# A change to a kernel

A Trainium2 kernel in raw Bass. Each change is traced through the code before it is run; then its result is given, and at the end why.

## The inputs

From the reference program:

~~~python
D_MODEL = 1024
BATCH = 1
SEQ = 256
DEPTH = 1
DEC_BATCH = 8
DEC_SEQ = 1
PAST_LEN = 2048
PAGE_SIZE = 128
GDN_HEADS = 4
GDN_DK = 128
GDN_DV = 128
CONV_WIDTH = 4
GDN_CHUNK = 64
MLA_HEADS = 4
MLA_NOPE = 128
MLA_ROPE = 64
MLA_V = 128
MLA_Q_RANK = 384
MLA_KV_RANK = 256
ROPE_THETA = 10000.0
Q_BLOCK = 128
MLA_SCALE = (MLA_NOPE + MLA_ROPE) ** -0.5
MEM_TOKENS = 256
X_HEADS = 4
X_HEAD_DIM = D_MODEL // X_HEADS
N_EXPERTS = 32
TOP_K = 4
D_FF = D_MODEL
SWIGLU_LIMIT = 7.0
SWIGLU_ALPHA = 1.702
NORM_EPS = 1e-6
GDN_QK_W = GDN_HEADS * GDN_DK
GDN_V_W = GDN_HEADS * GDN_DV
CONV_CH = 2 * GDN_QK_W + GDN_V_W
MLA_OUT_W = MLA_HEADS * MLA_V
MIX_WIDTH = GDN_V_W + MLA_OUT_W
IN_SPLITS = (CONV_CH, GDN_V_W, GDN_HEADS, GDN_HEADS, MLA_Q_RANK, MLA_KV_RANK, MLA_ROPE)
IN_COLS = CONV_CH + GDN_V_W + 2 * GDN_HEADS + MLA_Q_RANK + MLA_KV_RANK + MLA_ROPE
kernel_name = 'hybrid_gdn_mla_xmem_moe_step'
~~~

The reference program's inputs, by name, type and shape:

~~~text
x_prompt: float32 [1, 256, 1024]
x_sample: float32 [8, 1, 1024]
state_gdn: float32 [1, 8, 4, 128, 128]
state_conv: float32 [1, 8, 3, 1536]
cache_latent: float32 [160, 1, 128, 256]
cache_krope: float32 [160, 1, 128, 64]
page_table: int32 [8, 16]
cache_mem_k: float32 [1, 8, 256, 4, 256]
cache_mem_v: float32 [1, 8, 256, 4, 256]
mem_prompt: float32 [1, 256, 1024]
norm_mix: float32 [1, 1024]
w_in: float32 [1, 1024, 2760]
conv_w: float32 [1, 4, 1536]
a_log: float32 [1, 4]
dt_bias: float32 [1, 4]
gdn_norm: float32 [1, 128]
q_norm: float32 [1, 384]
w_uq: float32 [1, 384, 4, 192]
kv_norm: float32 [1, 256]
w_uk: float32 [1, 256, 4, 128]
w_uv: float32 [1, 256, 4, 128]
w_out: float32 [1, 1024, 1024]
norm_x: float32 [1, 1024]
mem_norm: float32 [1, 1024]
w_xq: float32 [1, 1024, 1024]
w_xk: float32 [1, 1024, 1024]
w_xv: float32 [1, 1024, 1024]
w_xo: float32 [1, 1024, 1024]
norm_ffn: float32 [1, 1024]
w_router: float32 [1, 1024, 32]
b_router: float32 [1, 32]
w_e1: float32 [1, 32, 1024, 2048]
b_e1: float32 [1, 32, 2048]
w_e2: float32 [1, 32, 1024, 1024]
b_e2: float32 [1, 32, 1024]
norm_final: float32 [1024]
~~~

## The kernel

This version passes the check below. Parts that the changes do not touch are left out, as marked.

~~~python
import numpy as np
import concourse.bass as bass
from concourse import mybir
F32 = mybir.dt.float32
BF16 = mybir.dt.bfloat16
I32 = mybir.dt.int32
ALU = mybir.AluOpType
ACT = mybir.ActivationFunctionType
AX = mybir.AxisListType.X
P = 128
D = 1024
KD = D // P
SEQ, DEC = 256, 8
TOK = SEQ + DEC
NT = 3
ROWS = (P, P, DEC)
H = 4
# ... lines 18 to 30 left out
MEM = 256
# ... lines 32 to 36 left out
C_ID, C_ONE, C_TRI, C_BLK, C_LVL = 0, 128, 256, 384, 512
# ... lines 38 to 51 left out
V_CONV, V_MIX, V_MEM, V_X, V_FFN, V_Q, V_GDN, V_ALL = 0, 48, 56, 64, 72, 80, 83, 84
# ... lines 53 to 83 left out
        self.sem, self.n = sem, 0
# ... lines 85 to 106 left out
def cols(t):
    return slice(t * P, t * P + ROWS[t])
def build(nc, x_prompt, x_sample, state_gdn, state_conv, cache_latent, cache_krope, page_table,
          cache_mem_k, cache_mem_v, mem_prompt, norm_mix, w_in, conv_w, a_log, dt_bias, gdn_norm,
          q_norm, w_uq, kv_norm, w_uk, w_uv, w_out, norm_x, mem_norm, w_xq, w_xk, w_xv, w_xo,
          norm_ffn, w_router, b_router, w_e1, b_e1, w_e2, b_e2, norm_final, const_f32, const_bf16,
          y_prompt, y_sample, gdn_prompt, conv_prompt, lat_prompt, kr_prompt, memk_prompt,
          memv_prompt, gdn_sample, conv_sample, lat_sample, kr_sample):
    recent = []
    def sem(name, lasting=False):
        s = nc.alloc_semaphore(name)
        if not lasting:
            recent.append(s)
        return s
    def clear_semaphores():
        nc.clear_and_free_semaphores(list(recent))
        nc.all_engine_barrier()
        recent.clear()
# ... lines 125 to 128 left out
    res = keep("res", [P, NT, D])
    xnT = keep("xnT", [P, KD, TOK])
    arena = keep("arena", [P, ARENA])
    small = keep("small", [P, 64])
    ps = nc.alloc_psum_tensor("ps", [P, 8, 512], F32)
    def c_(at, n=P, rows=P):
        return cst[0:rows, at:at + n]
    ident = c_(C_ID)
    dve_chain, act_chain, pool_chain = (Chain(sem(n, True)) for n in ("dve_steps", "act_steps", "pool_steps"))
    stored = sem("outputs_stored", True)
    n_stored = [0]
    def store(eng, dst, src):
        n_stored[0] += 16
        eng.dma_start(dst, src).then_inc(stored, 16)
    const_loaded, ident_loaded, x_loaded, vec_loaded = sem("const_loaded"), sem("ident_loaded"), sem("x_loaded", True), sem("vec_loaded")
# ... lines 144 to 151 left out
    def norm_steps(tag, src, tiles, gain_at, ready, ready_at, at, dst=None, kept=None, banks=range(8)):
        squared, varied, rooted, scaled = (sem(f"{tag}_{n}") for n in ("squared", "varied", "rooted", "scaled"))
        turned, emptied = sem(f"{tag}_turned"), sem(f"{tag}_emptied")
# ... lines 155 to 157 left out
        dst = xnT if dst is None else dst
        n, nb = len(tiles), len(banks)
        def squares(act):
            act.wait_ge(ready, ready_at)
            for t in tiles:
                act_chain.link(act, nc.scalar.activation(junk[0:ROWS[t], :], src[0:ROWS[t], t, :], ACT.Square,
                                                        accum_out=small[0:ROWS[t], t:t + 1]))
            nc.scalar.copy(small[:, 3:4], small[:, 3:4]).then_inc(squared, 1)
            act.wait_ge(varied, 1)
            nc.scalar.activation(small[:, 4:4 + n], small[:, 4:4 + n], ACT.Sqrt).then_inc(rooted, 1)
        def factors(dve):
            dve.wait_ge(squared, 1)
            nc.vector.tensor_scalar(small[:, 4:4 + n], small[:, 0:n], 1.0 / D, EPS, ALU.mult, ALU.add).then_inc(varied, 1)
            dve.wait_ge(rooted, 1)
            dve_chain.link(dve, nc.vector.reciprocal(small[:, 8:8 + n], small[:, 4:4 + n]))
        def scale(dve, i):
            t, place = tiles[i], i % 2 if kept is None else i
            if i >= 2 and kept is None:
                dve.wait_ge(turned, 2 * (i - 1))
            nc.vector.tensor_scalar(xs[0:ROWS[t], place, :], src[0:ROWS[t], t, :], small[0:ROWS[t], 8 + t:9 + t], None, ALU.mult).then_inc(scaled, 1)
        def turn(pe, i):
            r, place = ROWS[tiles[i]], i % 2 if kept is None else i
            pe.wait_ge(scaled, i + 1)
            for j in range(2):
                if 2 * i + j >= nb:
                    pe.wait_ge(emptied, 2 * i + j - nb + 1)
                for k in range(4):
                    last = pe.transpose(ps[:, banks[(2 * i + j) % nb], k * P:k * P + r],
                                        xs[0:r, place, (4 * j + k) * P:(4 * j + k + 1) * P], c_(C_ID, r, r))
                last.then_inc(turned, 1)
        def take_out(dve, i):
            r = ROWS[tiles[i]]
            for j in range(2):
                dve.wait_ge(turned, 2 * i + j + 1)
# ... lines 192 to 200 stand in the diff
                squares(act)
            @block.vector
            def _(dve):
                factors(dve)
                scale(dve, 0)
                for i in range(len(tiles)):
                    if i + 1 < len(tiles):
                        scale(dve, i + 1)
                    take_out(dve, i)
            @block.tensor
            def _(pe):
                for i in range(len(tiles)):
                    turn(pe, i)
# ... lines 214 to 217 left out
    cp = heads.take([P, CB, SEQ + TAPS - 1])
# ... lines 219 to 232 left out
    S = keepers.take([P, H, P])
# ... lines 234 to 246 left out
    knT = brief.take([P, H, SEQ])
# ... lines 248 to 280 left out
    early = res[:, :, :].rearrange("p t n -> p (t n)")
# ... lines 282 to 284 left out
    ml = {n: sem("mla_" + n) for n in ("w_loaded", "uq_loaded", "kvn_loaded", "var", "root", "lat_ready", "kr_ready", "turned",
# ... lines 286 to 311 left out
    ap = {n: sem("att_" + n) for n in ("scored", "max", "exp", "probs", "turned", "pt_ready", "out")}
    def rope(dve, dst, src, tmp, cos, sin):
        half = ROPE // 2
        x1, x2 = (src[..., 0:half], src[..., half:ROPE])
        o1, o2 = (dst[..., 0:half], dst[..., half:ROPE])
# ... lines 317 to 325 left out
    for _ in range(2):
# ... lines 327 to 351 left out
    g1 = {n: sem("gdn_" + n) for n in (
        "squared", "summed", "added", "rooted", "inverted", "neg_abs", "exp", "plus1", "ln", "gates", "sums", "sums_read",
        "exp_sums", "rows_exp", "rows_made", "rows_off", "row_min", "dec_exp", "betas", "betas_read", "turned", "turned_read",
        "products")}
    with nc.Block() as block:
        @block.sync
        def _(sp):
            for t in range(2):
                sp.dma_start(res[:, t, :], x_prompt[0, t * P:(t + 1) * P, :]).then_inc(tile_loaded[t], 16)
            sp.dma_start(res[0:DEC, 2, :], x_sample[:, 0, :]).then_inc(tile_loaded[2], 16)
# ... lines 362 to 383 left out
            sp.wait_ge(stored, n_stored[0])
        @block.gpsimd
        def _(pool):
            pool.wait_ge(ml["idx"], 1)
            pool.wait_ge(rest_proj, 7)
            load_sequence(pool, 0)
        @block.tensor
        def _(pe):
# ... lines 392 to 470 left out
            for t in range(NT):
# ... lines 472 to 478 left out
                pe.transpose(lat_bank(t, 1, 2 * P, r)[0:ROPE], kr[0:r, t, :], i).then_inc(ml["turned"], 1)
# ... lines 480 to 533 left out
            for t in range(2):
# ... lines 535 to 540 left out
                last.then_inc(g1["turned"], 1)
# ... lines 542 to 570 left out
            for h in range(H):
                pe.wait_ge(ap["probs"], h + 1)
                if h == 2:
# ... lines 574 to 576 left out
                    pe.matmul(ps[0:DEC, 3, 0:DEC * H], krT[:, SEQ:TOK], qrp[:, 0, :, 0:H], start=False, stop=True).then_inc(ml["snew"], 1)
# ... lines 578 to 581 left out
                last.then_inc(ap["turned"], 1)
            for h in range(H):
                pe.wait_ge(ap["pt_ready"], h + 1)
# ... lines 585 to 587 left out
                pe.matmul(ps[:, bank, P:SEQ], vtok[:, 1, h * P:(h + 1) * P], pT[:, h, SEQ:384], start=False, stop=True).then_inc(ap["out"], 1)
        @block.vector
        def _(dve):
# ... lines 591 to 684 left out
            for t in range(NT):
                r = ROWS[t]
                dve.wait_ge(ml["turned"], t + 1)
                nc.vector.tensor_tensor(cqT[:, :, cols(t)], lat_out(t, 0, 3, r), rep(vec[:, V_Q:V_Q + 3], [P, 3, r]), ALU.mult)
                nc.vector.tensor_copy(latT[:, :, cols(t)], lat_out(t, 1, 2, r))
                nc.vector.tensor_copy(krT[0:ROPE, cols(t)], lat_bank(t, 1, 2 * P, r)[0:ROPE]).then_inc(ml["moved"], 1)
# ... lines 691 to 743 left out
            for t in range(2):
                dve.wait_ge(g1["turned"], t + 1)
# ... lines 746 to 761 left out
            def scaled(h):
# ... lines 763 to 766 left out
                nc.vector.tensor_scalar(sc[:, h, P:384], sc[:, h, P:384], total[:, 1:2], None, ALU.mult).then_inc(ap["probs"], 1)
# ... lines 768 to 784 left out
        def _(act):
# ... lines 786 to 795 left out
            nc.scalar.activation(small[:, 4:4 + NT], small[:, 0:NT], ACT.Sqrt, scale=1.0 / D, bias=small[:, 48:49]).then_inc(x_rooted, 1)
# ... lines 797 to 799 left out
            for j in range(4):
                last = nc.scalar.activation(rest[0:DEC, 2, QUARTER * j:QUARTER * (j + 1)], ps[32 * j:32 * j + DEC, 7, 0:QUARTER], ACT.Copy,
                                            scale=small[32 * j:32 * j + DEC, 11:12])
            last.then_inc(rest_moved, 1)
            def rest_out(n):
                t, (a, b), bank = REST_ORDER[n]
                act.wait_ge(rest_proj, n + 2)
                nc.scalar.activation(rest[:, t, a:b], ps[:, bank, 0:b - a], ACT.Copy, scale=small[:, 8 + t:9 + t]).then_inc(rest_moved, 1)
# ... lines 808 to 850 left out
            for t in range(NT):
                r = ROWS[t]
                act.wait_ge(ml["qr_turned"], t + 1)
                nc.scalar.copy(qrT[0:ROPE, :, cols(t)], ps[0:ROPE, QR_BANKS[t], :].rearrange("p (h n) -> p h n", h=H)[:, :, 0:r]).then_inc(ml["qr_moved"], 1)
            for h in range(H):
                act.wait_ge(ml["k_made"], h + 1)
                nc.scalar.copy(knT[:, h, :], ps[:, h % 2, 0:SEQ]).then_inc(ml["k_moved"], 1)
# ... lines 858 to 874 left out
            for h in range(H):
                act.wait_ge(ap["turned"], h + 1)
                nc.scalar.copy(pT[:, h, :], ps[:, SC_BANKS[h], 0:384]).then_inc(ap["pt_ready"], 1)
# ... lines 878 to 880 left out
    clear_semaphores()
# ... lines 882 to 884 left out
    def sampled_pe(pe, k):
        b, m = k // 4, k % 4
        def turn(p):
            n, tile = 2 * k + p, 4 * m + 2 * p
            lat, krc = lat_slots[b % NSLOT], kr_slots[b % NSLOT]
            if n > 0:
                pe.wait_ge(sa["even_moved"], n)
            for j in range(2):
                pe.transpose(ps[:, 5, j * P:(j + 1) * P], lat[:, tile, j * P:(j + 1) * P], ident)
            pe.transpose(ps[:, 5, 2 * P:3 * P], krc[:, tile:tile + 2, :].rearrange("p i n -> p (i n)"), ident).then_inc(sa["even_turned"], 1)
            if n > 0:
                pe.wait_ge(sa["odd_moved"], n)
            for j in range(2):
                last = pe.transpose(ps[:, 6, j * P:(j + 1) * P], lat[:, tile + 1, j * P:(j + 1) * P], ident)
            last.then_inc(sa["odd_turned"], 1)
# ... lines 900 to 995 left out
    with nc.Block() as block:
# ... lines 997 to 999 left out
        def _(dve):
            link = lambda ins: dve_chain.link(dve, ins)
            for t in range(2):
                link(nc.vector.tensor_tensor(CT[:, t], LT[:, t], level(0), ALU.mult))
                nc.vector.tensor_tensor(XT[:, t], rep1(ident, [P, H, P]), CT[:, t], ALU.subtract).then_inc(x0, 1)
# ... lines 1005 to 1027 left out
        def _(act):
            for m in range(1, LEVELS):
                for t in range(2):
                    act.wait_ge(y_made, 2 * (m - 1) + t + 1)
                    if m > 1:
                        act.wait_ge(z_made, 2 * (m - 2) + t + 1)
                    nc.scalar.copy(Y[:, t], ps[:, t, :].rearrange("p (h n) -> p h n", h=H)).then_inc(y_moved, 1)
                for after_z in (False, True):
                    for k in level_steps(m, after_z):
                        sampled_act(act, k)
        @block.sync
        def _(sp):
            sp.dma_start(st[:, :, :], state_gdn[0].rearrange("b h k v -> k (b h) v")).then_inc(state_loaded, 16)
        @block.gpsimd
        def _(pool):
            for b in range(1, NSLOT):
                load_sequence(pool, b)
            for k in range(STEP_SCAN):
                sampled_pool(pool, k)
        @block.tensor
        def _(pe):
            for t in range(2):
                pe.wait_ge(x0, t + 1)
                for h in range(H):
                    last = pe.transpose(ps[:, 2 + t, h * P:(h + 1) * P], XT[:, t, h, :], ident)
# ... lines 1053 to 1078 left out
    NC = SEQ // CHUNK
    seen, v_ready, add_made, s_ready, o_made = (sem(n) for n in ("scan_seen", "scan_v_ready", "scan_add_made", "scan_s_ready", "scan_o_made"))
    with nc.Block() as block:
        @block.scalar
        def _(act):
            for k in range(STEP_SCAN, STEP_HEAD):
                sampled_act(act, k)
        @block.gpsimd
        def _(pool):
            for k in range(STEP_SCAN, STEP_HEAD):
                sampled_pool(pool, k)
# ... lines 1090 to 1119 left out
        def _(pe):
            for i in range(NC):
                t, r = i // 2, CHUNK * (i % 2)
                rows = slice(r, r + CHUNK)
                if i > 0:
                    pe.wait_ge(s_ready, i)
                    for h in range(H):
                        last = pe.matmul(ps[rows, 0, h * P:(h + 1) * P], wT[:, t, h, rows], S[:, h, :], start=True, stop=True)
                    last.then_inc(seen, 1)
                    for h in range(H):
                        pe.matmul(ps[rows, 2 + t, h * P:(h + 1) * P], qTe[:, t, h, rows], S[:, h, :], start=True, stop=True)
                for k in chunk_steps(i, 0):
                    sampled_pe(pe, k)
                pe.wait_ge(v_ready, i + 1)
                for h in range(H):
                    last = pe.matmul(ps[:, 1, h * P:(h + 1) * P], kd[rows, t, h, :], vnew[rows, t, h, :], start=True, stop=True)
                last.then_inc(add_made, 1)
                for k in chunk_steps(i, 1):
                    sampled_pe(pe, k)
            pe.wait_ge(s_ready, NC)
            for t in range(2):
                for h in range(H):
                    last = pe.matmul(ps[:, t, h * P:(h + 1) * P], iT[:, t, h, :], vnew[:, t, h, :], start=True, stop=True)
                last.then_inc(o_made, 1)
    AT_WK, AT_MEMT, AT_MV, AT_WOUT, AT_WV, AT_WXQ, AT_WXO = 0, 8192, 10240, 12288, 20480, 28672, 36864
    AT_QX, AT_MKT = AT_WOUT + 3 * D, AT_WOUT + 3 * D + KD * TOK
# ... lines 1146 to 1153 stand in the diff
    gn = {n: sem("gnorm_" + n) for n in ("sig", "var", "root", "ready", "turned")}
    place = Arena(arena, AT_HEADS)
    osq, sig = place.take([P, NT * H, P]), place.take([P, NT, H * P])
    o3 = otok[:, :, :, :].rearrange("p t h n -> p (t h) n")
    sm = {n: sem("smp_" + n) for n in ("padded", "seen", "read", "outer", "updated")}
    with nc.Block() as block:
        @block.sync
        def _(sp):
            for half in range(2):
                load_w_out(sp, half)
# ... lines 1164 to 1170 stand in the diff
        def _(act):
            sampled_act(act, STEP_HEAD)
            act.wait_ge(sm["seen"], 1)
            nc.scalar.activation(sig, rest[:, :, Z0:Z0 + H * P], ACT.Sigmoid).then_inc(gn["sig"], 1)
            sampled_act(act, STEP_HEAD + 1)
            for h in range(H):
                for k in head_steps(h):
                    sampled_act(act, k)
                if h == 2:
                    act.wait_ge(gn["var"], 1)
                    nc.scalar.activation(gw[:, 1, :], gw[:, 1, :], ACT.Sqrt).then_inc(gn["root"], 1)
        @block.gpsimd
        def _(pool):
            for k in range(STEP_HEAD, STEPS):
                sampled_pool(pool, k)
        @block.vector
        def _(dve):
            link = lambda ins: dve_chain.link(dve, ins)
            q_s, k_s = (qkv[:, i * H:(i + 1) * H, SEQ:TOK] for i in range(2))
# ... lines 1190 to 1233 left out
            for t in range(NT):
                dve.wait_ge(gn["turned"], t + 1)
                nc.vector.tensor_scalar(yT[:, 0:H, cols(t)], ps[:, t, :].rearrange("p (h n) -> p h n", h=H)[:, :, 0:ROWS[t]],
                                        vec[:, V_GDN:V_GDN + 1], None, ALU.mult)
        @block.tensor
        def _(pe):
            pe.wait_ge(sm["padded"], 1)
            for i, a in ((1, 0), (2, P)):
                for h in range(H):
                    pe.matmul(ps[32 * h:32 * h + DEC, 1, a:a + P], qkv[:, i * H + h, SEQ:TOK], ident, start=True, stop=True, tile_position=(0, 32 * h))
# ... lines 1244 to 1265 left out
            for t in range(NT):
# ... lines 1267 to 1270 left out
                last.then_inc(gn["turned"], 1)
    clear_semaphores()
    jn = {n: sem("join_" + n) for n in ("turned", "max", "exp", "coef", "coef_turned", "ready", "summed", "out_ready", "out", "y")}
# ... lines 1274 to 1282 left out
    def join_products(pe, stage):
        if stage == 0:
            pe.transpose(ps[0:DEC, 7, 0:P], lmax, ident)
            pe.transpose(ps[0:DEC, 7, P:2 * P], lsum, ident).then_inc(jn["turned"], 1)
# ... lines 1287 to 1306 left out
    def join_exps(act):
        act.wait_ge(jn["max"], 1)
        nc.scalar.activation(part, part, ACT.Exp, scale=MLA_SCALE)
        nc.scalar.activation(own, own, ACT.Exp, scale=MLA_SCALE).then_inc(jn["exp"], 1)
    def join_weights(dve):
# ... lines 1312 to 1314 left out
        dve.wait_ge(jn["turned"], 1)
# ... lines 1316 to 1336 left out
    def join_out(dve):
        dve.wait_ge(jn["out"], 1)
        nc.vector.tensor_copy(yT[:, H:2 * H, SEQ:TOK], ps[:, 7, 0:H * DEC].rearrange("p (h b) -> p h b", h=H)).then_inc(jn["y"], 1)
    def no_more(engine, stage=None):
        pass
    def add_projection(tag, src, w, loaded, at, sync, vector, tensor=no_more, scalar=no_more):
        made = sem(f"{tag}_made")
        with nc.Block() as block:
            @block.sync
            def _(sp):
                sync(sp)
            @block.scalar
            def _(act):
                scalar(act)
            @block.tensor
            def _(pe):
                tensor(pe, 0)
                pe.wait_ge(loaded, at)
                for t in range(2):
                    for n in range(2):
                        for k in range(KD):
                            last = pe.matmul(ps[:, 2 * t + n, :], src[:, k, cols(t)], w[:, k, n * 512:(n + 1) * 512],
                                             start=(k == 0), stop=(k == KD - 1))
                        last.then_inc(made, 1)
                        tensor(pe, 2 * t + n + 1)
                for k in range(KD):
                    for j in range(4):
                        last = pe.matmul(ps[32 * j:32 * j + DEC, 4, 0:D // 4], src[:, k, cols(2)], w[:, k, j * D // 4:(j + 1) * D // 4],
                                         start=(k == 0), stop=(k == KD - 1), tile_position=(0, 32 * j))
                last.then_inc(made, 1)
            @block.vector
            def _(dve):
                vector(dve, 0)
                dve.wait_ge(x_loaded, 32)
                for t in range(2):
                    for n in range(2):
                        dve.wait_ge(made, 2 * t + n + 1)
                        r = res[:, t, n * 512:(n + 1) * 512]
                        nc.vector.tensor_tensor(r, r, ps[:, 2 * t + n, :], ALU.add)
                        vector(dve, 2 * t + n + 1)
                dve.wait_ge(made, 5)
                for j in range(4):
                    r = res[0:DEC, 2, j * D // 4:(j + 1) * D // 4]
                    nc.vector.tensor_tensor(r, r, ps[32 * j:32 * j + DEC, 4, 0:D // 4], ALU.add)
    states_stored = n_stored[0]
    def load_cross_weights(sp):
        sp.wait_ge(jn["summed"], 1)
# ... lines 1384 to 1394 stand in the diff
    def tensor_beside_mix(pe, stage):
        if stage < 4:
            join_products(pe, stage)
        if stage in (2, 3):
            turn(pe, stage - 2)
        if stage == 4:
            pe.wait_ge(jn["y"], 1)
    def vector_beside_mix(dve, stage):
        if stage == 0:
            join_weights(dve)
            factors(dve)
            scale(dve, 0)
            scale(dve, 1)
            join_sum(dve)
        if stage == 2:
            take_out(dve, 0)
            join_out(dve)
        if stage == 4:
            take_out(dve, 1)
    add_projection("mix_out", yT, wout, wout_loaded, 32, load_cross_weights, vector_beside_mix, tensor_beside_mix, scalar_beside_mix)
    mk = Arena(arena, AT_QX).take([P, 2, D])
    mkT = Arena(arena, AT_MKT).take([P, KD, MEM])
    mv = Arena(arena, AT_MV).take([P, 2, D])
    qxT = Arena(arena, AT_QX).take([P, KD, TOK])
    oxT = xnT
    G = 4
    Kx = Arena(arena, AT_WK).take([P, G, 2, D])
# ... lines 1422 to 1481 stand in the diff
    full = [sem(f"ring{s}_full", True) for s in range(RING)]
    free = [sem(f"ring{s}_free", True) for s in range(RING)]
    FILLS = 24
    def fill(sp, n, e):
        s, x = n % RING, n % 2
        if n < 16:
            k = n // 2
            src = w_e1[0, bass.ds(e + x, 1), k * P:(k + 1) * P, :].rearrange("a p n -> (a p) n")
            sp.dma_start(ring[s], src).then_inc(full[s], 16)
        else:
            k = 2 * ((n - 16) // 2)
            src = w_e2[0, bass.ds(e + x, 1), k * P:(k + 2) * P, :].rearrange("a (k p) n -> p (a k) n", p=P)
            sp.dma_start(ring[s].rearrange("p (k n) -> p k n", k=2), src).then_inc(full[s], 16)
    after_wxq = Arena(arena, AT_WXQ)
# ... lines 1496 to 1540 stand in the diff
                for i in (2 * h, 2 * h + 1):
                    last = nc.scalar.activation(scx[:, i, :], ps[:, 4 + h, (i % 2) * MEM:(i % 2 + 1) * MEM], ACT.Exp,
                                                bias=small[:, 30 + i:31 + i], scale=X_SCALE, accum_out=small[:, 38 + i:39 + i])
                last.then_inc(cx["exp"], 1)
# ... lines 1545 to 1555 stand in the diff
                    negative_max(h + 1)
                dve.wait_ge(cx["exp"], h + 1)
# ... lines 1558 to 1569 stand in the diff
    MAXR = -(-TOK // SLOTS)
    PAIRS = NE // 2
    QROWS = 32 * (XPARTS - 1) + DEC
    early_moe = Arena(arena, AT_WXQ)
    b1 = early_moe.take([3 * NE, 3 * D], BF16)
    pick = early_moe.take([3 * NE, NE * SLOTS], BF16)
    wr = early_moe.take([P, KD, NE])
# ... lines 1577 to 1592 left out
    assert early_moe.at <= AT_WXO
    bias = Arena(arena, AT_MV).take([3 * NE, 3 * D])
    assert AT_WOUT == AT_MV + 2048
# ... lines 1596 to 1600 left out
    KTx = after_wxq.take([P, 2, KD, MEM])
    qpad = after_wxq.take([P, KD, DEC, 32])
    assert after_wxq.at <= AT_LEFT_S
    after_mkT = Arena(arena, AT_MKT + KD * MEM)
# ... lines 1605 to 1608 left out
    before_picked = Arena(arena, AT_MKT + KD * MEM)
    pS = before_picked.take([P, MEM])
    pST = before_picked.take([P, 2, 16, H])
    xq = Arena(arena, AT_WXO + KD * D).take([P, D], BF16)
    after_ring = Arena(arena, AT_WOUT + 2048)
# ... lines 1614 to 1618 left out
    late_moe = Arena(arena, AT_WXO)
    AT_MOE = AT_WXO
# ... lines 1621 to 1629 left out
    mo = {n: sem("moe_" + n, n.endswith("loaded")) for n in (
        "r_loaded", "b_loaded", "pick_loaded", "bias_cast", "bias_left", "bias_ready", "router_ready", "cleared", "made", "joined", "squared", "first_half",
        "rooted", "scaled", "turned", "moved", "part", "left", "parts_ready", "resq", "logits", "top", "sel", "exp", "exps", "pos", "total", "rounds")}
    def x_part(t, i):
        return xp[:, t, i, :] if t < 2 else xq[32 * i:32 * i + DEC, :]
    nf = Arena(arena, AT_WOUT + 2048).take([P, D])
# ... lines 1636 to 1642 left out
    def wait_y(eng, it):
        eng.wait_ge(free[23 % RING], it * 2 + 2)
    def n_rounds(eng):
        return eng.value_load(rounds[0:1, 0:1], min_val=1, max_val=MAXR)
    def last_pair(eng):
        return eng.value_load(rounds[0:1, 1:2], min_val=PAIRS - 1, max_val=MAXR * PAIRS - 1)
    with nc.Block() as block:
# ... lines 1650 to 1655 stand in the diff
            for b in range(G):
                sp.wait_ge(sx["scored"], b + 1)
                sp.dma_start(Kx[:, b], cache_mem_k[0, G + b].rearrange("(s p) h n -> p s (h n)", p=P)).then_inc(kx_loaded[b], 16)
            for b in range(G):
                sp.wait_ge(sx["scored"], G + b + 1)
                sp.dma_start(Kx[:, b], cache_mem_v[0, G + b].rearrange("(s p) h n -> p s (h n)", p=P)).then_inc(kx_loaded[b], 16)
            sp.dma_start(wr, w_router[0].rearrange("(k p) n -> p k n", p=P)).then_inc(mo["r_loaded"], 16)
# ... lines 1663 to 1665 left out
            for n in range(8, RING):
                fill(sp, n, 0)
            sp.wait_ge(sx["out"], 2)
            for n in range(4, 8):
                fill(sp, n, 0)
            sp.wait_ge(mo["bias_ready"], 1)
            for n in (1, 2):
                fill(sp, n, 0)
# ... lines 1674 to 1676 left out
            with sp.Fori(0, nr * PAIRS - 1) as it:
                e = sp.snap((it % PAIRS) * 2)
                after = sp.snap(((it + 1) % PAIRS) * 2)
                for n in range(RING, FILLS):
                    sp.wait_ge(free[n % RING], it * 2 + 1)
                    fill(sp, n, e)
                for n in range(RING):
                    sp.wait_ge(free[n % RING], it * 2 + 2)
                    fill(sp, n, after)
            final = last_pair(sp)
            for n in range(RING, FILLS):
                sp.wait_ge(free[n % RING], final * 2 + 1)
                fill(sp, n, NE - 2)
            sp.wait_ge(fn["done"], 1)
            store(sp, y_sample[:, 0, :], res[0:DEC, 2, :])
            for t in range(2):
                for n in range(2):
                    sp.wait_ge(fn["done"], 2 + 2 * t + n)
                    store(sp, y_prompt[0, t * P:(t + 1) * P, n * 512:(n + 1) * 512], res[:, t, n * 512:(n + 1) * 512])
            sp.wait_ge(stored, n_stored[0])
        @block.tensor
        def _(pe):
# ... lines 1699 to 1707 left out
            def expert_bias(it, a, banks):
                mine = pick[:, bass.ds(pe.snap((it % PAIRS) * P), P)] if type(it) is not int else pick[:, 0:P]
                for i, bank in enumerate(banks):
# ... lines 1711 to 1734 left out
            def output(it):
                pe.wait_ge(lp["act"], it + 1)
                for k in range(KD):
                    last = pe.transpose(ps[:, 6 + k // 4, (k % 4) * P:(k % 4 + 1) * P], lin[:, k * P:(k + 1) * P], ident)
# ... lines 1739 to 1767 left out
            def turn_keys(m):
                n, s = m // 2, m % 2
                if s == 0:
                    pe.wait_ge(kx_loaded[n % G], 16 * (n // G + 1))
# ... lines 1772 to 1774 left out
                for k in range(KD):
                    last = pe.transpose(ps[:, 2 * (m % 2) + k // 4, (k % 4) * P:(k % 4 + 1) * P], Kx[:, n % G, s, k * P:(k + 1) * P], ident)
                last.then_inc(sx["turned"], 1)
            def score(n):
                pe.wait_ge(sx["moved_act"], 2 * n + 2)
                pe.wait_ge(sx["moved_dve"], 2 * n + 2)
                for j in range(2):
                    for h in range(H):
                        last = pe.matmul(ps[32 * h:32 * h + 32, 4, 0:MEM], qpad[:, 2 * h + j, n, :], KTx[:, n % 2, 2 * h + j, :],
                                         start=(n == 0 and j == 0), stop=(n == DEC - 1 and j == 1), tile_position=(0, 32 * h))
                last.then_inc(sx["scored"], 1)
            def project(t, n, bank, steps):
                for k in steps:
                    last = pe.matmul(ps[:, bank, :], oxT[:, k, cols(t)], wxo[:, k, n * 512:(n + 1) * 512], start=(k == 0), stop=(k == KD - 1))
                if KD - 1 in steps:
                    last.then_inc(mo["made"], 1)
            def turn(t, half, bank):
                for k in range(4):
                    last = pe.transpose(ps[:, bank, k * P:(k + 1) * P], res[:, t, (4 * half + k) * P:(4 * half + k + 1) * P], ident)
                last.then_inc(mo["turned"], 1)
            def logits(t, bank, steps):
                for k in steps:
                    last = pe.matmul(ps[0:ROWS[t], bank, 0:NE], xT[:, k, cols(t)], wr[:, k, :], start=(k == 0), stop=(k == KD - 1))
# ... lines 1798 to 1811 left out
            pe.wait_ge(wxo_loaded, 16)
            project(0, 0, 0, range(KD))
            pe.wait_ge(sx["probs"], 1)
            for s in range(2):
                last = pe.transpose(ps[:, 5, s * P:(s + 1) * P], pS[:, s * P:(s + 1) * P], ident)
            last.then_inc(sx["p_turned"], 1)
            project(0, 1, 1, range(KD))
            pe.wait_ge(sx["pt_ready"], 1)
            pe.wait_ge(vx_loaded, 16)
            for g in range(2):
                for b in range(G if g else 0):
                    pe.wait_ge(kx_loaded[b], 48)
# ... lines 1824 to 1854 left out
            last.then_inc(mo["turned"], 1)
# ... lines 1856 to 1941 left out
        def _(act):
            def pair(it):
# ... lines 1944 to 1947 left out
                nc.scalar.activation(sg[:, :], glu[:, :], ACT.Sigmoid, scale=1.702).then_inc(lp["sig"], 1)
# ... lines 1949 to 1952 left out
            def squares(t, half=None):
                a, b = (0, D) if half is None else (512 * half, 512 * (half + 1))
                at = 3 if half == 0 else t
                return nc.scalar.activation(junk[t][0:ROWS[t], a:b], res[0:ROWS[t], t, a:b], ACT.Square, accum_out=stat[0:ROWS[t], at:at + 1])
# ... lines 1957 to 1962 left out
            for m in range(2 * DEC):
                act.wait_ge(sx["turned"], m + 1)
# ... lines 1965 to 1969 left out
            nc.scalar.activation(pS[:, :], ps[:, 4, 0:MEM], ACT.Exp, bias=small[:, 46:47], scale=X_SCALE, accum_out=small[:, 47:48]).then_inc(sx["exp"], 1)
# ... lines 1971 to 1996 left out
            squares(1, 0).then_inc(mo["first_half"], 1)
# ... lines 1998 to 2035 left out
            nc.scalar.activation(sg[:, 0:512], glu[:, 0:512], ACT.Sigmoid, scale=1.702).then_inc(fn["sig"], 1)
# ... lines 2037 to 2039 left out
            nc.scalar.activation(sg[:, 512:D], glu[:, 512:D], ACT.Sigmoid, scale=1.702).then_inc(fn["sig"], 1)
# ... lines 2041 to 2043 left out
            def squares(t, a, b, at):
                act_chain.link(act, nc.scalar.activation(glu[0:ROWS[t], a:b], res[0:ROWS[t], t, a:b], ACT.Square, accum_out=small[0:ROWS[t], at:at + 1]))
# ... lines 2046 to 2094 left out
        def _(dve):
# ... lines 2096 to 2099 left out
            def take_out(t, half, bank):
                nc.vector.tensor_copy(xT[:, 4 * half:4 * half + 4, cols(t)], ps[:, bank, :].rearrange("p (k n) -> p k n", k=4)).then_inc(mo["moved"], 1)
            def scale(t, a=0, b=D):
                nc.vector.tensor_scalar(left[t][:, a:b], res[0:ROWS[t], t, a:b], stat[0:ROWS[t], 9 + t:10 + t], None, ALU.mult).then_inc(mo["scaled"], 1)
# ... lines 2104 to 2133 left out
            def take_keys(m):
                dve.wait_ge(sx["turned"], m + 1)
# ... lines 2136 to 2152 left out
            nc.vector.tensor_scalar(pS[:, :], pS[:, :], small[:, 48:49], None, ALU.mult).then_inc(sx["probs"], 1)
# ... lines 2154 to 2156 left out
            nc.vector.tensor_copy(pST.rearrange("p s b h -> p s h b"), ps[:, 5, 0:2 * P].rearrange("p (s h b) -> p s h b", s=2, h=H)[:, :, :, 0:16]).then_inc(sx["pt_ready"], 1)
# ... lines 2158 to 2164 left out
            for half in range(2):
                dve.wait_ge(mo["turned"], half + 1)
# ... lines 2167 to 2169 left out
            for g in range(2):
                dve.wait_ge(sx["o_turned"], g + 1)
                for h in range(H):
                    src = ps[:, (6, 2)[g] + h // 2, :].rearrange("p (k b n) -> p k b n", k=4, b=G)[:, 2 * (h % 2):2 * (h % 2) + 2, :, h]
# ... lines 2174 to 2186 left out
            dve.wait_ge(mo["turned"], 3)
            nc.vector.tensor_copy(xT[:, :, cols(2)], ps[:, 6, 0:KD * DEC].rearrange("p (k n) -> p k n", k=KD)).then_inc(mo["moved"], 1)
# ... lines 2189 to 2194 left out
            dve.wait_ge(mo["turned"], 4)
# ... lines 2196 to 2204 left out
            dve.wait_ge(mo["turned"], 5)
# ... lines 2206 to 2346 left out
~~~

## The check

Each version is built for the chip and then run in the instruction-level simulator with its race detector on. The run must end, and the outputs must be finite and agree with the reference within bounds. A version can fail by a data race, a semaphore race, a deadlock, NaN or inf, wrong values, a read of memory that it has not written, or a refusal by the build. The simulator fills memory that was never written with NaN and refuses most reads of bytes that still belong to an earlier tile.

## Change 1, to the kernel above

~~~diff
--- before.py
+++ after.py
@@ -192,9 +192,9 @@
                 nc.vector.tensor_tensor(dst[:, 4 * j:4 * j + 4, cols(tiles[i])],
                                         ps[:, banks[(2 * i + j) % nb], :].rearrange("p (k n) -> p k n", k=4)[:, :, 0:r],
                                         rep(vec[:, gain_at + 4 * j:gain_at + 4 * j + 4], [P, 4, r]), ALU.mult).then_inc(emptied, 1)
-        return squares, factors, scale, turn, take_out
+        return squares, factors, scale, turn, take_out, emptied
     def normed_transposed(tag, src, tiles, *rest_of, **named):
-        squares, factors, scale, turn, take_out = norm_steps(tag, src, tiles, *rest_of, **named)
+        squares, factors, scale, turn, take_out, _ = norm_steps(tag, src, tiles, *rest_of, **named)
         with nc.Block() as block:
             @block.scalar
             def _(act):
@@ -1146,8 +1146,8 @@
     weight = lambda at: Arena(arena, at).take([P, KD, D])
     wk, wv, wout, wxq, wxo = (weight(at) for at in (AT_WK, AT_WV, AT_WOUT, AT_WXQ, AT_WXO))
     memt = Arena(arena, AT_MEMT).take([P, 2, D])
-    mem_loaded, wkv_loaded, wout_loaded, wxq_loaded, wxo_loaded = (
-        sem(n, True) for n in ("mem_loaded", "wkv_loaded", "wout_loaded", "wxq_loaded", "wxo_loaded"))
+    mem_loaded, wk_loaded, wv_loaded, wout_loaded, wxq_loaded, wxo_loaded = (
+        sem(n, True) for n in ("mem_loaded", "wk_loaded", "wv_loaded", "wout_loaded", "wxq_loaded", "wxo_loaded"))
     def load_w_out(sp, half):
         k = slice(4 * half, 4 * half + 4)
         sp.dma_start(wout[:, k], w_out[0, 512 * half:512 * (half + 1)].rearrange("(k p) n -> p k n", p=P)).then_inc(wout_loaded, 16)
@@ -1164,7 +1164,7 @@
             store(sp, gdn_prompt[0, 0].rearrange("h k v -> k h v"), S[:, :, :])
             sp.wait_ge(sa["pv_done"], DEC)
             sp.dma_start(memt, mem_prompt[0].rearrange("(t p) d -> p t d", p=P)).then_inc(mem_loaded, 16)
-            sp.dma_start(wk, w_xk[0].rearrange("(k p) n -> p k n", p=P)).then_inc(wkv_loaded, 16)
+            sp.dma_start(wk, w_xk[0].rearrange("(k p) n -> p k n", p=P)).then_inc(wk_loaded, 16)
             sp.wait_ge(sm["updated"], H)
             store(sp, gdn_sample[0].rearrange("b h k v -> k (b h) v"), st[:, :, :])
         @block.scalar
@@ -1384,11 +1384,11 @@
         sp.dma_start(res[:, 0:2, :], x_prompt[0].rearrange("(t p) d -> p t d", p=P)).then_inc(x_loaded, 16)
         sp.dma_start(res[0:DEC, 2, :], x_sample[:, 0, :]).then_inc(x_loaded, 16)
         sp.wait_ge(jn["out"], 1)
-        sp.dma_start(wv, w_xv[0].rearrange("(k p) n -> p k n", p=P)).then_inc(wkv_loaded, 16)
+        sp.dma_start(wv, w_xv[0].rearrange("(k p) n -> p k n", p=P)).then_inc(wv_loaded, 16)
         sp.wait_ge(stored, states_stored)
         sp.dma_start(wxq, w_xq[0].rearrange("(k p) n -> p k n", p=P)).then_inc(wxq_loaded, 16)
     memT = Arena(arena, AT_WXO).take([P, KD, MEM])
-    squares, factors, scale, turn, take_out = norm_steps("mem", memt, (0, 1), V_MEM, mem_loaded, 16, AT_WXO + KD * MEM, dst=memT, banks=(5, 6))
+    squares, factors, scale, turn, take_out, _ = norm_steps("mem", memt, (0, 1), V_MEM, mem_loaded, 16, AT_WXO + KD * MEM, dst=memT, banks=(5, 6))
     def scalar_beside_mix(act):
         join_exps(act)
         squares(act)
@@ -1422,60 +1422,8 @@
     Vx = Arena(arena, AT_WV).take([P, G, 2, D])
     kx_loaded = [sem(f"xkey{b}_loaded", True) for b in range(G)]
     vx_loaded = sem("xvalue_loaded", True)
-    squares, factors, scale, turn, take_out = norm_steps("x", res, (0, 1, 2), V_X, x_loaded, 32, AT_WOUT, banks=(6, 7))
+    squares, factors, scale, turn, take_out, x_emptied = norm_steps("x", res, (0, 1, 2), V_X, x_loaded, 32, AT_WOUT, banks=(6, 7))
     keys_stored = [0]
-    kv_made, kv_moved, mk_turned = sem("kv_made"), sem("kv_moved"), sem("mk_turned")
-    with nc.Block() as block:
-        @block.sync
-        def _(sp):
-            sp.wait_ge(kv_moved, 8)
-            store(sp, memk_prompt[0, 0].rearrange("(t p) h n -> p t (h n)", p=P), mk)
-            store(sp, memv_prompt[0, 0].rearrange("(t p) h n -> p t (h n)", p=P), mv)
-            for b in range(G):
-                sp.dma_start(Kx[:, b], cache_mem_k[0, b].rearrange("(s p) h n -> p s (h n)", p=P)).then_inc(kx_loaded[b], 16)
-            sp.dma_start(Vx, cache_mem_v[0, 0:G].rearrange("b (s p) h n -> p b s (h n)", p=P)).then_inc(vx_loaded, 16)
-            keys_stored[0] = n_stored[0]
-        @block.tensor
-        def _(pe):
-            pe.wait_ge(wkv_loaded, 32)
-            i = 0
-            for w in range(2):
-                for t in range(2):
-                    for n in range(2):
-                        if i >= 6:
-                            pe.wait_ge(kv_moved, i - 5)
-                        for k in range(KD):
-                            last = pe.matmul(ps[:, i % 6, :], memT[:, k, cols(t)], (wk, wv)[w][:, k, n * 512:(n + 1) * 512], start=(k == 0), stop=(k == KD - 1))
-                        last.then_inc(kv_made, 1)
-                        if 1 <= i <= NT:
-                            turn(pe, i - 1)
-                        i += 1
-            pe.wait_ge(kv_moved, 6)
-            for j in range(4):
-                for k in range(2):
-                    for t in range(2):
-                        b = 2 * j + k
-                        last = pe.transpose(ps[:, 2 + j, (2 * k + t) * P:(2 * k + t + 1) * P], mk[:, t, b * P:(b + 1) * P], ident)
-                last.then_inc(mk_turned, 1)
-        @block.scalar
-        def _(act):
-            squares(act)
-        @block.vector
-        def _(dve):
-            factors(dve)
-            scale(dve, 0)
-            for i in range(8):
-                dve.wait_ge(kv_made, i + 1)
-                dst = (mk if i < 4 else mv)[:, (i // 2) % 2, (i % 2) * 512:(i % 2 + 1) * 512]
-                nc.vector.tensor_copy(dst, ps[:, i % 6, :]).then_inc(kv_moved, 1)
-                if i < NT - 1:
-                    scale(dve, i + 1)
-                if 1 <= i <= NT:
-                    take_out(dve, i - 1)
-            for j in range(4):
-                dve.wait_ge(mk_turned, j + 1)
-                nc.vector.tensor_copy(mkT[:, 2 * j:2 * j + 2, :].rearrange("p k n -> p (k n)"), ps[:, 2 + j, :])
-    clear_semaphores()
     RING = 12
     AT_RING = (AT_MEMT, AT_WOUT, AT_MV, AT_MKT, *(AT_WK + 2048 * i for i in range(4)), *(AT_WV + 2048 * i for i in range(4)))
     ring = [arena[:, at:at + 2048] for at in AT_RING]
@@ -1496,45 +1444,88 @@
     scx = after_wxq.take([P, 8, MEM])
     pTx = after_wxq.take([P, H, 2, SEQ])
     X_SCALE = XD ** -0.5
+    kv_made, kv_moved, mk_turned, mkT_ready = sem("kv_made"), sem("kv_moved"), sem("mk_turned"), sem("mkT_ready")
+    PARTS = ((0, 0), (0, 1), (1, 0), (1, 1), (0, 0), (1, 0), (0, 1), (1, 1))
     cx = {n: sem("cross_" + n) for n in ("q_made", "q_moved", "scored", "max", "exp", "probs", "turned", "pt_ready", "out", "out_moved")}
     with nc.Block() as block:
         @block.sync
         def _(sp):
+            fill(sp, 0, 0)
+            sp.wait_ge(kv_moved, 4)
+            store(sp, memk_prompt[0, 0].rearrange("(t p) h n -> p t (h n)", p=P), mk)
+            keys_stored[0] = n_stored[0]
+            for b in range(G):
+                sp.dma_start(Kx[:, b], cache_mem_k[0, b].rearrange("(s p) h n -> p s (h n)", p=P)).then_inc(kx_loaded[b], 16)
+            sp.wait_ge(kv_moved, 8)
+            store(sp, memv_prompt[0, 0].rearrange("(t p) h n -> p t (h n)", p=P), mv)
+            sp.dma_start(Vx, cache_mem_v[0, 0:G].rearrange("b (s p) h n -> p b s (h n)", p=P)).then_inc(vx_loaded, 16)
             sp.dma_start(wxo, w_xo[0].rearrange("(k p) n -> p k n", p=P)).then_inc(wxo_loaded, 16)
-            fill(sp, 0, 0)
         @block.tensor
         def _(pe):
+            def memory_part(i):
+                t, n = PARTS[i]
+                w = wk if i < 4 else wv
+                for k in range(KD):
+                    last = pe.matmul(ps[:, i % 4, :], memT[:, k, cols(t)], w[:, k, n * 512:(n + 1) * 512], start=(k == 0), stop=(k == KD - 1))
+                last.then_inc(kv_made, 1)
+            def probs_turned(h):
+                pe.wait_ge(cx["probs"], h + 1)
+                for q in range(2):
+                    for s in range(2):
+                        last = pe.transpose(ps[:, 4 + h, s * SEQ + q * P:s * SEQ + (q + 1) * P], scx[:, 2 * h + q, s * P:(s + 1) * P], ident)
+                last.then_inc(cx["turned"], 1)
+            pe.wait_ge(wk_loaded, 16)
+            for i in range(4):
+                memory_part(i)
+                if i < NT:
+                    turn(pe, i)
             pe.wait_ge(wxq_loaded, 16)
+            pe.wait_ge(x_emptied, 2 * NT)
             for c in range(KD):
-                if c >= 4:
+                if c < 4:
+                    pe.wait_ge(kv_moved, c + 1)
+                else:
                     pe.wait_ge(cx["q_moved"], c - 3)
                 for k in range(KD):
                     last = pe.matmul(ps[:, c % 4, 0:TOK], wxq[:, k, c * P:(c + 1) * P], xnT[:, k, :], start=(k == 0), stop=(k == KD - 1))
                 last.then_inc(cx["q_made"], 1)
+                if c == 3:
+                    for j in range(4):
+                        for k in range(2):
+                            for t in range(2):
+                                b = 2 * j + k
+                                last = pe.transpose(ps[:, 4 + j, (2 * k + t) * P:(2 * k + t + 1) * P], mk[:, t, b * P:(b + 1) * P], ident)
+                        last.then_inc(mk_turned, 1)
             pe.wait_ge(cx["q_moved"], KD)
             for h in range(H):
+                pe.wait_ge(mkT_ready, h + 1)
                 for q in range(2):
                     for k in range(2):
                         last = pe.matmul(ps[:, 4 + h, q * MEM:(q + 1) * MEM], qxT[:, 2 * h + k, q * P:(q + 1) * P], mkT[:, 2 * h + k, :], start=(k == 0), stop=(k == 1))
                 last.then_inc(cx["scored"], 1)
-            for h in range(H):
-                pe.wait_ge(cx["probs"], h + 1)
-                for q in range(2):
-                    for s in range(2):
-                        last = pe.transpose(ps[:, h, s * SEQ + q * P:s * SEQ + (q + 1) * P], scx[:, 2 * h + q, s * P:(s + 1) * P], ident)
-                last.then_inc(cx["turned"], 1)
+            pe.wait_ge(wv_loaded, 16)
+            memory_part(4)
+            probs_turned(0)
+            probs_turned(1)
+            memory_part(5)
+            probs_turned(2)
+            probs_turned(3)
+            memory_part(6)
+            memory_part(7)
             for k in range(KD):
-                pe.wait_ge(cx["pt_ready"], k // 2 + 1)
-                if k >= 4:
-                    pe.wait_ge(cx["out_moved"], k - 3)
+                pe.wait_ge(cx["pt_ready"], H)
+                pe.wait_ge(kv_moved, 6 if k < 4 else 8)
                 for s in range(2):
-                    last = pe.matmul(ps[:, 4 + k % 4, 0:SEQ], mv[:, s, k * P:(k + 1) * P], pTx[:, k // 2, s, :], start=(s == 0), stop=(s == 1))
+                    last = pe.matmul(ps[:, 4 + k if k < 4 else k - 4, 0:SEQ], mv[:, s, k * P:(k + 1) * P], pTx[:, k // 2, s, :], start=(s == 0), stop=(s == 1))
                 last.then_inc(cx["out"], 1)
         @block.scalar
         def _(act):
+            squares(act)
             act.wait_ge(stored, keys_stored[0])
             for c in range(KD):
                 act.wait_ge(cx["q_made"], c + 1)
+                if c == 0:
+                    act.wait_ge(mk_turned, 4)
                 nc.scalar.copy(qxT[:, c, :], ps[:, c % 4, 0:TOK]).then_inc(cx["q_moved"], 1)
             for h in range(H):
                 act.wait_ge(cx["max"], h + 1)
@@ -1545,11 +1536,29 @@
         @block.vector
         def _(dve):
             link = lambda ins: dve_chain.link(dve, ins)
+            def part_out(i):
+                t, n = PARTS[i]
+                dve.wait_ge(kv_made, i + 1)
+                nc.vector.tensor_copy((mk if i < 4 else mv)[:, t, n * 512:(n + 1) * 512], ps[:, i % 4, :]).then_inc(kv_moved, 1)
             def negative_max(h):
                 dve.wait_ge(cx["scored"], h + 1)
                 m = small[:, 30 + 2 * h:32 + 2 * h]
                 link(nc.vector.tensor_reduce(m, ps[:, 4 + h, :].rearrange("p (q n) -> p q n", q=2), AX, ALU.max))
                 nc.vector.tensor_scalar(m, m, -X_SCALE, None, ALU.mult).then_inc(cx["max"], 1)
+            def probs_out(h):
+                dve.wait_ge(cx["turned"], h + 1)
+                nc.vector.tensor_copy(pTx[:, h, :, :].rearrange("p s n -> p (s n)"), ps[:, 4 + h, :]).then_inc(cx["pt_ready"], 1)
+            factors(dve)
+            scale(dve, 0)
+            for i in range(4):
+                if i < NT - 1:
+                    scale(dve, i + 1)
+                part_out(i)
+                if i < NT:
+                    take_out(dve, i)
+            for j in range(4):
+                dve.wait_ge(mk_turned, j + 1)
+                nc.vector.tensor_copy(mkT[:, 2 * j:2 * j + 2, :].rearrange("p k n -> p (k n)"), ps[:, 4 + j, :]).then_inc(mkT_ready, 1)
             negative_max(0)
             for h in range(H):
                 if h + 1 < H:
@@ -1558,12 +1567,19 @@
                 total = small[:, 38 + 2 * h:40 + 2 * h]
                 link(nc.vector.reciprocal(total, total))
                 nc.vector.tensor_tensor(scx[:, 2 * h:2 * h + 2, :], scx[:, 2 * h:2 * h + 2, :], rep(total, [P, 2, MEM]), ALU.mult).then_inc(cx["probs"], 1)
-            for h in range(H):
-                dve.wait_ge(cx["turned"], h + 1)
-                nc.vector.tensor_copy(pTx[:, h, :, :].rearrange("p s n -> p (s n)"), ps[:, h, :]).then_inc(cx["pt_ready"], 1)
+            part_out(4)
+            probs_out(0)
+            probs_out(1)
+            part_out(5)
+            probs_out(2)
+            probs_out(3)
+            part_out(6)
+            part_out(7)
             for k in range(KD):
                 dve.wait_ge(cx["out"], k + 1)
-                nc.vector.tensor_copy(oxT[:, k, 0:SEQ], ps[:, 4 + k % 4, 0:SEQ]).then_inc(cx["out_moved"], 1)
+                nc.vector.tensor_copy(oxT[:, k, 0:SEQ], ps[:, 4 + k if k < 4 else k - 4, 0:SEQ]).then_inc(cx["out_moved"], 1)
+    clear_semaphores()
+    memory_stored = n_stored[0]
     sx = {n: sem("scross_" + n) for n in ("cleared", "q_ready", "turned", "moved_act", "moved_dve", "scored", "max", "exp", "probs", "p_turned",
                                           "pt_ready", "out", "o_moved_act", "o_moved_dve", "o_turned", "o_done")}
     XPARTS = 3
@@ -1650,6 +1666,7 @@
         @block.sync
         def _(sp):
             fill(sp, 3, 0)
+            sp.wait_ge(stored, memory_stored)
             for i in range(3):
                 sp.dma_start(bias[i * NE:(i + 1) * NE, 0:2 * D], b_e1[0]).then_inc(mo["b_loaded"], 16)
                 sp.dma_start(bias[i * NE:(i + 1) * NE, 2 * D:3 * D], b_e2[0]).then_inc(mo["b_loaded"], 16)
~~~

### Trace

1. Hunks in order.
   - `norm_steps` also returns `emptied`; `normed_transposed` drops it.
   - `wkv_loaded` splits into `wk_loaded` and `wv_loaded`, each raised once by 16.
   - The "mem" norm unpacks six values; the "x" norm keeps `x_emptied` (banks 6, 7).
   - The separate key/value block and its `clear_semaphores()` go.
   - The cross block takes over their work: sync (fill 0, `mk` store, `Kx`, `mv` store, `Vx`, `wxo`), PE (`PARTS`, banks 0–3, 4–7), ACT `squares`, DVE `part_out`/`probs_out`, new `mkT_ready`.
   - A `clear_semaphores()` and `memory_stored` follow that block.
   - The next block's sync waits `stored >= memory_stored` before the `bias` loads.

2. Arena addresses. `wk` 0–8192, `memt` 8192–10240, `mv` 10240–12288, `AT_WOUT` 12288, `AT_QX` = 12288+3072 = 15360. `mk` is 15360–17408; `qxT` (8·264 = 2112) is 15360–17472, over `mk`. `AT_MKT` = 17472, `mkT` to 19520. `wv` 20480–28672, `wxq` 28672–36864, `memT` 36864–38912 under `wxo`. `scx` 28672–30720 and `pTx` 30720–32768 lie in `wxq`.

3. Does `fill(sp, 0, 0)` at the top overwrite live `memt`? `memt` is read by "mem" `squares` and `scale` in the mix block only. Blocks must end ordered: the passing code's `squares(act)` reads `res`, which DVE updates in the mix block, behind only `x_loaded`. The fill therefore meets no reader.

4. Opening phase by hand. PE: `wk_loaded` 16, part 0 into bank 0, `turn(0)` into 6, 7 after `scaled` 1. DVE: `scale(0)`, `scale(1)`, `part_out(0)`, `take_out(0)` raises `emptied` to 2. PE: part 1 into bank 1, `turn(1)` waits `emptied` 1 then 2. DVE i=1: `scale(2)` waits `turned` 2, from `turn(0)`; then `part_out(1)`, `take_out(1)` to `emptied` 4. PE `turn(2)` waits 3 and 4. DVE i=2 takes out the last tile, `emptied` 6; i=3 only `part_out(3)`. Each wait is met by an instruction that does not depend on the waiter, so no cycle.

5. Does a query product read an unfinished `xnT`? `pe.wait_ge(x_emptied, 2 * NT)` is 6, all three tiles' two halves. It also frees banks 6, 7 for the transposes of `mk`.

6. Query banks. c=0..3 wait `kv_moved` 1..4, so bank c has been read by DVE. c=4..7 wait `q_moved` 1..4. The `mk` transposes after c=3 follow `kv_moved` 4, so all four key quarters exist; PARTS 0–3 are (0,0),(0,1),(1,0),(1,1), matching the `mk` slices.

7. Can ACT overwrite `mk` by `qxT` too soon? ACT waits `stored >= keys_stored[0]` and at c=0 `mk_turned` 4. PE issues those transposes before c=4's wait on `q_moved`, so ACT is not waiting on a blocked PE. `keys_stored[0]` is set in the sync body, which stands before the scalar body and is traced first if bodies run as written, the reading the printed order supports.

8. Can the `mv` store's increments satisfy that wait early, as the Trainium skill's DMA page warns for two DMAs sharing a semaphore? The `mv` store waits `kv_moved` 8, which needs `memory_part(7)`, behind `pe.wait_ge(cx["q_moved"], KD)`, which needs ACT past its `stored` wait. Earlier stores were waited for by `sp.wait_ge(stored, states_stored)`. Only the `mk` store is in flight at that wait, so the increments that meet it are unique.

9. Scores. Bank 4+h is written after `mkT_ready` h+1, when DVE has copied bank 4+j, j=h, and `mkT` rows 2h, 2h+1 come from exactly that copy. DVE's `negative_max(h+1)` works on bank 5+h while ACT's Exp works on bank 4+h. The PSUM page of the Trainium skill makes bank × quadrant the unit of collision; these banks differ, and the same bank passes from DVE to ACT through `max`.

10. Value parts. `memory_part(4..7)` reuse banks 0–3; their last readers are ACT copies c=4..7, covered by `q_moved` 8. No `kv_moved` wait is needed because each bank is written once here. `wv_loaded` 16 precedes them. Indices: 4 (0,0), 5 (1,0), 6 (0,1), 7 (1,1).

11. Does the interleaving deadlock? PE: part 4, turned 0, 1, part 5, turned 2, 3, parts 6, 7. `probs_turned(h)` needs `probs` h+1, all raised by DVE's loop before `part_out(4)`, and that loop needs only scores already issued and ACT's exps. DVE then drains in PE's order. No cycle. `probs_turned(h)` overwrites bank 4+h after `probs`, which follows `exp`, so ACT has finished reading.

12. Outputs. k=0..3 read `mv` columns 0–511, parts 4 and 5, `kv_moved` 6; k=4..7 need parts 6 and 7, wait 8. Banks 4..7 were drained by `probs_out` (`pt_ready` 4), banks 0..3 by `part_out` (`kv_moved` 8). DVE reads `4 + k if k < 4 else k - 4`, the same expression. Each bank is used once, so dropping the `out_moved` wait costs nothing. `oxT` overwrites `xnT` after all query products have ended.

13. Loads over old data. `Kx` over `wk` follows `kv_moved` 4; `Vx` over `wv` and `wxo` over `memT` follow `kv_moved` 8. `pTx` and `scx` over `wxq` follow `q_moved` 8. All read-to-write orders hold through PE then DVE.

14. After the block: can `bias` at 10240 overwrite `mv` under its store? `sp.wait_ge(stored, memory_stored)` stands ahead of the three loads, and no later store is issued first. `fill(sp, 3, 0)` ahead of it touches 17472–19520, `mkT`, whose readers ended. `fill` into ring 2 follows `bias_ready`. Hidden lines might touch `AT_MV`.

15. The moved clear covers x-norm, `kv_*`, `cx`; `stored`, `kx_loaded`, `vx_loaded`, `wxo_loaded`, `full` are lasting, so in-flight DMAs raise none that is cleared. `sx` is allocated afterwards.

16. Every place closes. The riskiest access is ACT's `qxT` write over `mk` while its store and transposes may be pending; `act.wait_ge(stored, keys_stored[0])` with `act.wait_ge(mk_turned, 4)` closes it. The forecast is a pass, with residual doubt in hidden lines.

Verdict before the run: it passes the check (chance of passing: 87 in 100).

### Result

The version passed the check. It also gave the right result on a Trainium2 chip.

## Why change 1 passed

A near version failed with a data race:

~~~text
RaceCondition: Single-core race (core 0)
WRITE(arena) without proper synchronization with prior op READ(arena) that updates outputs_stored to 176, but this WRITE only waited on outputs_stored >= 160. Both are SDMA packets (numbered per (queue, engine) ring, over the whole run, in the order their producers registered them): prior is packets on HWDGE queue of SP (qSPDynamicHW) engines 0,1,2,3,4,5,6,7,8,9,10,11,12,13,14,15 (#43 on engine 0); current is packets on HWDGE queue of SP (qSPDynamicHW) engines 0,1,2,3,4,5,6,7,8,9,10,11,12,13,14,15 (#47 on engine 0): the two DMAs spray these bytes over their engines differently (or the simulato [cut]
[cut]
~~~

From that version to this one:

~~~diff
--- before.py
+++ after.py
@@ -1580,4 +1580,5 @@
                 nc.vector.tensor_copy(oxT[:, k, 0:SEQ], ps[:, 4 + k if k < 4 else k - 4, 0:SEQ]).then_inc(cx["out_moved"], 1)
     clear_semaphores()
+    memory_stored = n_stored[0]
     sx = {n: sem("scross_" + n) for n in ("cleared", "q_ready", "turned", "moved_act", "moved_dve", "scored", "max", "exp", "probs", "p_turned",
                                           "pt_ready", "out", "o_moved_act", "o_moved_dve", "o_turned", "o_done")}
@@ -1666,4 +1667,5 @@
         def _(sp):
             fill(sp, 3, 0)
+            sp.wait_ge(stored, memory_stored)
             for i in range(3):
                 sp.dma_start(bias[i * NE:(i + 1) * NE, 0:2 * D], b_e1[0]).then_inc(mo["b_loaded"], 16)
~~~

The easiest place to break was the `mv` store. `bias` and `mv` both start at `AT_MV`, and the first `b_e1` load fills columns 0 to 2047 of its first `NE` partitions, the whole 2048-word row that `mv` has on each of them.

The old kernel set `keys_stored[0]` after both stores, so ACT's `act.wait_ge(stored, keys_stored[0])` covered the `mv` store too. The change sets it after the `mk` store alone. `memory_stored = n_stored[0]` with `sp.wait_ge(stored, memory_stored)` restores the missing 16 before the loads.

The near version lacks those two lines and raced: a read raising `outputs_stored` to 176 against a write that waited only for 160. The message does not name the DMAs. Likely the read is the `mv` store and the write the first `bias` load: SP issues the `Vx`, `wxo` and `fill(sp, 3, 0)` transfers between them, which fits packets #43 and #47 on engine 0.

The rule comes from the message and from the Trainium skill's DMA page: sharing a queue does not order two DMAs that spray the shared bytes over their engines differently, so the later one must be ordered behind the first one's completion, here by SP's wait on its semaphore. This version also gave the right result on a chip; the near version's chip behaviour is not run.

The trace in hindsight. Step 14 decided it: it asks whether `bias` can overwrite `mv` under its store and closes on `sp.wait_ge(stored, memory_stored)`. One slip there: "the three loads" is six, two `dma_start` calls in each of three trips; the wait stands ahead of all six. Step 16 names the `qxT` write over `mk` as riskiest; the near run broke at step 14's place. Step 3 infers the ordering of blocks from other passing code, step 7 assumes the sync body is traced before the scalar body, and step 14 leaves unprinted uses of `AT_MV` open; the pass settles all three for this version in the simulator.

To carry over. When a semaphore count is narrowed to cover fewer stores so that one consumer can start earlier, check which later DMA overwrites the source of each dropped store, and that its issuing engine is ordered behind the full count, by its own wait or by another engine's wait and a Block's end after it.
